# A change to a kernel

A Trainium2 kernel in Tile. Each change is traced through the code before it is run; then its result is given, and at the end why.

## The reference

~~~python
import jax, jax.numpy as jnp
from jax import lax
import numpy as np
D_MODEL = 1024
BATCH = 1
SEQ = 1024
DEPTH = 1
CHUNK = 64
N_META = 16
Q_BLOCK = 128
HEAD_DIM = 64
N_HEADS_FOX = 8
N_HEADS_SB = 8
WIDTH_FOX = N_HEADS_FOX * HEAD_DIM
WIDTH_SB = N_HEADS_SB * HEAD_DIM
D_FF = 2816
CONV_WIDTH = 3
EPS = 1e-6
SPLIT_SIZES = (WIDTH_FOX, WIDTH_FOX, WIDTH_FOX, N_HEADS_FOX,
               WIDTH_SB, WIDTH_SB, WIDTH_SB, D_MODEL, D_MODEL)
PROJ_WIDTH = sum(SPLIT_SIZES)
SPLIT_POINTS = tuple(sum(SPLIT_SIZES[:i + 1]) for i in range(len(SPLIT_SIZES) - 1))
kernel_name = "hybrid_fox_stickbreak_convffn_block"
def rms_norm(x, g):
    xf = x.astype(jnp.float32)
    y = xf * lax.rsqrt(jnp.mean(xf * xf, axis=-1, keepdims=True) + EPS)
    return (y * g.astype(jnp.float32)).astype(x.dtype)
def _split_heads(t, n_heads):
    b, l, _ = t.shape
    return t.reshape(b, l, n_heads, HEAD_DIM).transpose(0, 2, 1, 3)
def _merge_heads(t):
    b, h, l, d = t.shape
    return t.transpose(0, 2, 1, 3).reshape(b, l, h * d)
def forgetting_attention(q, k, v, log_f):
    seq_len = q.shape[2]
    scale = HEAD_DIM ** -0.5
    c = jnp.cumsum(log_f, axis=-1)
    outs = []
    for start in range(0, seq_len, Q_BLOCK):
        end = min(start + Q_BLOCK, seq_len)
        s = jnp.einsum('bhqd,bhkd->bhqk', q[:, :, start:end], k[:, :, :end],
                       preferred_element_type=jnp.float32) * scale
        s = s + c[:, :, start:end, None] - c[:, :, None, :end]
        t_pos = jnp.arange(start, end)[:, None]
        s_pos = jnp.arange(end)[None, :]
        s = jnp.where(s_pos <= t_pos, s, -jnp.inf)
        p = jax.nn.softmax(s, axis=-1)
        outs.append(jnp.einsum('bhqk,bhkd->bhqd', p.astype(v.dtype), v[:, :, :end]))
    return jnp.concatenate(outs, axis=2)
def stick_breaking_attention(q, k, v):
    seq_len = q.shape[2]
    scale = HEAD_DIM ** -0.5
    outs = []
    for start in range(0, seq_len, Q_BLOCK):
        end = min(start + Q_BLOCK, seq_len)
        z = jnp.einsum('bhqd,bhkd->bhqk', q[:, :, start:end], k[:, :, :end],
                       preferred_element_type=jnp.float32) * scale
        t_pos = jnp.arange(start, end)[:, None]
        s_pos = jnp.arange(end)[None, :]
        causal = s_pos < t_pos
        log_keep = jnp.where(causal, jax.nn.log_sigmoid(-z), 0.0)
        later = lax.cumsum(log_keep, axis=3, reverse=True) - log_keep
        a = jnp.where(causal, jnp.exp(jax.nn.log_sigmoid(z) + later), 0.0)
        outs.append(jnp.einsum('bhqk,bhkd->bhqd', a.astype(v.dtype), v[:, :, :end]))
    return jnp.concatenate(outs, axis=2)
def causal_depthwise_conv(u, w, b):
    seq_len = u.shape[1]
    up = jnp.pad(u, ((0, 0), (CONV_WIDTH - 1, 0), (0, 0)))
    out = b.astype(u.dtype)
    for i in range(CONV_WIDTH):
        out = out + w[i] * up[:, i:i + seq_len]
    return out
def setup_inputs(seed: int = 0) -> dict:
    key = jax.random.key(seed)
    ks = jax.random.split(key, 13)
    x = jax.random.normal(ks[0], (BATCH, SEQ, D_MODEL), jnp.float32)
    meta_tokens = jax.random.normal(ks[1], (N_META, D_MODEL), jnp.float32)
    norm_gains = 1.0 + 0.05 * jax.random.normal(ks[2], (DEPTH, 4, D_MODEL), jnp.float32)
    w_in = jax.random.normal(ks[3], (DEPTH, D_MODEL, PROJ_WIDTH), jnp.float32) * D_MODEL ** -0.5
    b_forget = jax.random.uniform(ks[4], (DEPTH, N_HEADS_FOX), jnp.float32, minval=1.0, maxval=6.0)
    w_o_fox = jax.random.normal(ks[5], (DEPTH, WIDTH_FOX, D_MODEL), jnp.float32) * WIDTH_FOX ** -0.5
    w_o_sb = jax.random.normal(ks[6], (DEPTH, WIDTH_SB, D_MODEL), jnp.float32) * WIDTH_SB ** -0.5
    w_out = jax.random.normal(ks[7], (DEPTH, D_MODEL, D_MODEL), jnp.float32) * D_MODEL ** -0.5
    w_up = jax.random.normal(ks[8], (DEPTH, D_MODEL, 2 * D_FF), jnp.float32) * D_MODEL ** -0.5
    conv_w = jax.random.normal(ks[9], (DEPTH, CONV_WIDTH, 2 * D_FF), jnp.float32) * CONV_WIDTH ** -0.5
    conv_b = 0.02 * jax.random.normal(ks[10], (DEPTH, 2 * D_FF), jnp.float32)
    w_down = jax.random.normal(ks[11], (DEPTH, D_FF, D_MODEL), jnp.float32) * D_FF ** -0.5
    return {"x": x, "meta_tokens": meta_tokens, "norm_gains": norm_gains, "w_in": w_in,
            "b_forget": b_forget, "w_o_fox": w_o_fox, "w_o_sb": w_o_sb, "w_out": w_out,
            "w_up": w_up, "conv_w": conv_w, "conv_b": conv_b, "w_down": w_down}
def reference(x, meta_tokens, norm_gains, w_in, b_forget, w_o_fox, w_o_sb, w_out,
              w_up, conv_w, conv_b, w_down):
    batch = x.shape[0]
    meta = jnp.broadcast_to(meta_tokens[None].astype(x.dtype), (batch, N_META, D_MODEL))
    h = jnp.concatenate([meta, x], axis=1)
    for layer in range(DEPTH):
        xn = rms_norm(h, norm_gains[layer, 0])
        proj = xn @ w_in[layer]
        q_a, k_a, v_a, f_a, q_b, k_b, v_b, g_a, g_b = jnp.split(proj, SPLIT_POINTS, axis=-1)
        log_f = jax.nn.log_sigmoid((f_a + b_forget[layer]).astype(jnp.float32))
        o_a = forgetting_attention(_split_heads(q_a, N_HEADS_FOX), _split_heads(k_a, N_HEADS_FOX),
                                   _split_heads(v_a, N_HEADS_FOX), log_f.transpose(0, 2, 1))
        o_b = stick_breaking_attention(_split_heads(q_b, N_HEADS_SB), _split_heads(k_b, N_HEADS_SB),
                                       _split_heads(v_b, N_HEADS_SB))
        y_a = _merge_heads(o_a) @ w_o_fox[layer]
        y_b = _merge_heads(o_b) @ w_o_sb[layer]
        mixed = (jax.nn.sigmoid(g_a) * y_a + jax.nn.sigmoid(g_b) * y_b) @ w_out[layer]
        h = h + rms_norm(mixed, norm_gains[layer, 1])
        xn = rms_norm(h, norm_gains[layer, 2])
        u = causal_depthwise_conv(xn @ w_up[layer], conv_w[layer], conv_b[layer])
        u_gate, u_val = jnp.split(u, 2, axis=-1)
        ffn = (jax.nn.gelu(u_gate, approximate=True) * u_val) @ w_down[layer]
        h = h + rms_norm(ffn, norm_gains[layer, 3])
    return h[:, N_META:]
_drawn_inputs = setup_inputs
def setup_inputs(seed=0):
    import zlib
    import numpy as np
    out = dict(_drawn_inputs(seed))
    spreads = {}
    factors = {'conv_b': 3.51}
    for name, (base, spread) in spreads.items():
        noise = np.random.default_rng([zlib.crc32(name.encode()), seed]).standard_normal(out[name].shape)
        drawn = base * np.exp(spread * noise) if base else spread * noise
        out[name] = __import__('jax').numpy.asarray(drawn.astype(out[name].dtype))
    for name, factor in factors.items():
        out[name] = (out[name] * factor).astype(out[name].dtype)
    return out
~~~

## The kernel

This version passes the check below. Parts that the changes do not touch are left out, as marked.

~~~python
from contextlib import ExitStack
import numpy as np
import concourse.bass as bass
import concourse.tile as tile
from concourse import mybir
from concourse._compat import with_exitstack
F32 = mybir.dt.float32
F32R = mybir.dt.float32r
BF16 = mybir.dt.bfloat16
AF = mybir.ActivationFunctionType
ALU = mybir.AluOpType
AX = mybir.AxisListType
PSUM = bass.MemoryType.PSUM
DRAM = bass.MemoryType.DRAM
P = 128
D = 1024
KT = 8
NM = 16
NX = 1024
L = NM + NX
A0 = 14
NA = L - A0
NH = 8
DH = 64
DFF = 2816
# ... lines 26 to 32 stand in the diff
    w = -(-n // k)
    w += w % 2
# ... lines 35 to 42 stand in the diff
    cp = ctx.enter_context(tc.tile_pool(name="cst", bufs=1))
# ... lines 44 to 55 stand in the diff
    nc.sync.dma_start(cb, conv)
    bfs = cp.tile([NH, 1], F32, name="bfs")
    nc.sync.dma_start(bfs, bfg)
    eps = cp.tile([P, 1], F32, name="eps")
    nc.vector.memset(eps, EPS)
    one1 = cp.tile([P, 1], F32, name="one1")
    nc.vector.memset(one1, 1.0)
    one_sq = cp.tile([P, P], F32, name="one_sq")
    nc.vector.memset(one_sq, 1.0)
    identb = cp.tile([P, P], BF16, name="identb")
    nc.vector.tensor_copy(identb, ident)
    maskb = cp.tile([P, 2, P], BF16, name="maskb")
    nc.vector.tensor_copy(maskb[:, 0, :], cs[:, P : 2 * P])
    nc.vector.tensor_copy(maskb[:, 1, :], cs[:, 2 * P : 3 * P])
    def sub(eng, dst, a, hi):
# ... lines 71 to 81 stand in the diff
    def products(ps, hi, lo, xs, k0, k1, n0, n1):
        xh, xl = xs
        for k in range(k0, k1):
            for s, (w, x) in enumerate(((hi, xh), (hi, xl), (lo, xh))):
                nc.tensor.matmul(
                    ps,
                    w[:, k * P : (k + 1) * P],
                    x[:, k - k0, n0:n1],
                    start=(k == k0 and s == 0),
                    stop=(k == k1 - 1 and s == 2),
                )
    def rstd_row(sqs, w, sb, psp, tag, name):
        n = -(-w // P)
        ps = psp.tile([P, 512], F32, tag=tag, name=f"rp_{name}")
# ... lines 96 to 102 stand in the diff
        nc.vector.reciprocal(rt[:, :n], rt[:, :n])
        dg = sb.tile([P, 4, P], F32, tag="diag", bufs=1, name=f"dg_{name}")
        nc.vector.tensor_tensor(dg[:, :n, :], ident.unsqueeze(1).to_broadcast([P, n, P]),
                                rt[:, :n].unsqueeze(2).to_broadcast([P, n, P]), op=ALU.mult)
        pr = psp.tile([P, 512], F32, tag=tag, name=f"rr_{name}")
        f0 = w // P
        nc.tensor.matmul(pr[:, : f0 * P], one_sq, dg[:, :f0, :].rearrange("p a b -> p (a b)"), start=True, stop=True)
        if f0 < n:
            nc.tensor.matmul(pr[:, f0 * P : w], one_sq, dg[:, f0, f0 * P - at[f0] :], start=True, stop=True)
        return pr[:, :w]
    od = [[dr.tile([P, NA], F32, name=f"od{b}{p}") for p in range(4)] for b in range(2)]
    gd = [dr.tile([P, NA], F32, name=f"gd{i}") for i in range(16)]
    hd = [dr.tile([P, KT, n1 - n0], F32, name=f"hd{i}") for i, (n0, n1) in enumerate(PCA)]
    cd = dr.tile([NH, 2, L], F32, name="cd")
    px = ExitStack()
    xp = px.enter_context(tc.tile_pool(name="xp", reuse_waits="tile", bufs=1, side="right"))
    with ExitStack() as pa:
        xs = []
# ... lines 121 to 174 stand in the diff
        for i in range(2):
            t = ap1.tile([48, 256], F32R, name=f"ptm{i}")
            nc.vector.memset(f(t), 0.0)
            ptm.append(t)
            t = ap1.tile([66, L], F32R, name=f"qb{i}")
            nc.vector.memset(f(t[64:66, :]), 1.0)
            qb.append(t)
            t = ap1.tile([48, 2, 2, DH], F32R, name=f"vm{i}")
            nc.vector.memset(f(t), 0.0)
            vms.append(t)
        smini = [ap1.tile([2, NH, NM], F32, name=f"smini{b}") for b in range(2)]
        vmini = [ap1.tile([P, DH], F32, name=f"vmini{b}") for b in range(2)]
        def v_pair(b, p):
            hi, lo = load_w(wv[b * 4 + p], KT * P, f"v{b}{p}")
            vt = ap1.tile([P, L], F32, tag="vt", name=f"vt{b}{p}")
            for i, (n0, n1) in enumerate(PCS):
                ps = pl.tile([P, 512], F32, tag="lin", name=f"pv{b}{p}{i}")
# ... lines 192 to 194 left out
            for g in range(2):
                pt = psT.tile([P, 4, 2, DH], F32, tag="tr", name=f"vtr{b}{p}{g}")
                for j in range(4):
                    c0 = NM + (4 * g + j) * P
# ... lines 199 to 202 left out
            pt = psT.tile([P, 4, 2, DH], F32, tag="tr", name=f"vtm{b}{p}")
            nc.tensor.transpose(pt[0:NM, 0, :, :].rearrange("p a b -> p (a b)"), vt[:, 0:NM], ident)
            vm = vms[p % 2]
            src = pt[0:NM, 0, :, :]
# ... lines 207 to 212 left out
            for hh in range(2):
                h = 2 * p + hh
                nc.sync.dma_start(vmini[b][NM * h : NM * (h + 1), :], st[:, hh, :])
            return vv, vm
        def qk_head(b, h):
            hi, lo = load_w(wqk[b * NH + h], KT * P, f"qk{b}{h}")
            q2 = ap2.tile([P, L], F32R, tag="q2", name=f"q2{b}{h}")
            k1 = ap2.tile([P, L], F32R, tag="k1", name=f"k1{b}{h}")
            k2 = ap2.tile([66, L], F32R, tag="k2", name=f"k2{b}{h}")
            sc = -0.125 if b == 0 else 0.125
            for i, (n0, n1) in enumerate(PCS):
                ps = pl.tile([P, 512], F32, tag="lin", name=f"pq{b}{h}{i}")
                w = n1 - n0
                products(ps[:, :w], hi, lo, xs[i], 0, KT, 0, w)
                nc.scalar.activation(q2[0:DH, n0:n1], ps[0:DH, :w], AF.Copy, scale=sc)
                nc.vector.scalar_tensor_tensor(q2[DH:P, n0:n1], ps[0:DH, :w], sc, f(q2[0:DH, n0:n1]),
                                               op0=ALU.mult, op1=ALU.subtract)
                nc.scalar.copy(k1[DH:P, n0:n1], ps[DH:P, :w])
                nc.vector.tensor_tensor(k2[0:DH, n0:n1], ps[DH:P, :w], f(k1[DH:P, n0:n1]), op=ALU.subtract)
            nc.sync.dma_start(f(k1[0:DH, :]), f(k1[DH:P, :]))
            if b == 0:
                nc.sync.dma_start(f(k2[64:66, :]), cd[h])
                q1 = qb[h % 2]
                nc.sync.dma_start(f(q1[0:DH, :]), f(q2[0:DH, :]))
                return q2, k1, q1[0:66, :], k2[0:66, :]
            return q2, k1, q2[0:DH, :], k2[0:DH, :]
        def scores(b, ps, q2, k1, q1, k2, t0, tn, s0, s1, diag):
            n = s1 - s0
            nc.tensor.matmul(ps[:tn, :n], q2[:, t0 : t0 + tn], k1[:, s0:s1], start=True, stop=False)
            nc.tensor.matmul(ps[:tn, :n], q1[:, t0 : t0 + tn], k2[:, s0:s1], start=False, stop=not diag)
            if diag:
                nc.tensor.matmul(ps[:, n - P : n], identb, maskb[:, b, :], start=False, stop=True)
        def weights_of(b, h, qk, i):
# ... lines 246 to 258 stand in the diff
                pss.append(ps)
                scores(b, ps, q2, k1, q1, k2, t0, P, s0, s1, s1 == w)
                if i == 0:
                    scores(b, ps[:, 256:272], q2, k1, q1, k2, A0, 2, 0, NM, False)
                    nc.scalar.copy(smini[b][:, h, :], ps[0:2, 256:272])
                if b == 0:
                    nc.vector.tensor_reduce(mx[:, k : k + 1], ps[:, :n], axis=AX.X, op=ALU.min)
                else:
                    nc.scalar.activation(kp[:, s0:s1], ps[:, :n], AF.Sigmoid, scale=-1.0)
                    nc.scalar.activation(pr[:, s0:s1], ps[:, :n], AF.Sigmoid)
            if b == 0:
                m = mx[:, 0:1]
                if len(pcs) > 1:
                    m = mx[:, 3:4]
                    nc.vector.tensor_reduce(m, mx[:, 0 : len(pcs)], axis=AX.X, op=ALU.min)
                for k, (s0, s1) in enumerate(pcs):
# ... lines 275 to 287 left out
        def attention(b, h, qk, vv, vm):
            p, hh = h // 2, h % 2
            for c in range(4):
                prs = [weights_of(b, h, qk, 2 * c + tb) for tb in range(2)]
                po = psO.tile([P, 256], F32, tag="o", name=f"po{b}{h}{c}")
                tm = psT.tile([P, 512], F32, tag="tr", name=f"tm{b}{h}{c}")
                for tb in range(2):
                    nc.tensor.transpose(tm[0:NM, tb * P : (tb + 1) * P], prs[tb][:, 0:NM], ident)
                pm = ptm[c % 2]
                nc.scalar.copy(pm[0:NM, :], tm[0:NM, 0:256])
                nc.vector.tensor_tensor(pm[32:48, :], tm[0:NM, 0:256], f(pm[0:NM, :]), op=ALU.subtract)
                nc.tensor.matmul(po, vm[:, hh, :, :].rearrange("p a b -> p (a b)"), pm, start=True, stop=False)
                for g in range(c + 1):
                    last = g == c
                    tl = [(2 * g, 0), (2 * g, 1)] + ([] if last else [(2 * g + 1, 0)]) + [(2 * g + 1, 1)]
                    tr = psT.tile([P, 512], F32, tag="tr", name=f"tr{b}{h}{c}{g}")
                    for x, (j, tb) in enumerate(tl):
# ... lines 305 to 311 stand in the diff
                        vj = vv[:, 2 * g + j, hh, :, :].rearrange("p a b -> p (a b)")
                        for s in range(2):
# ... lines 314 to 322 stand in the diff
                    mini(b)
        def mini(b):
            s = smini[b]
            w = ap1.tile([2, NH, NM], F32, name=f"mw{b}")
            nc.vector.tensor_tensor(
                s, s, minim[:, b * NM : (b + 1) * NM].unsqueeze(1).to_broadcast([2, NH, NM]), op=ALU.add)
            if b == 0:
                m = ap1.tile([2, NH], F32, name="mm")
                nc.vector.tensor_reduce(m, s, axis=AX.X, op=ALU.min)
                nc.vector.tensor_tensor(s, s, m.unsqueeze(2).to_broadcast([2, NH, NM]), op=ALU.subtract)
                nc.scalar.activation(w, s, AF.Exp, scale=-1.0)
                nc.vector.tensor_reduce(m, w, axis=AX.X, op=ALU.add)
                nc.vector.reciprocal(m, m)
                nc.vector.tensor_tensor(w, w, m.unsqueeze(2).to_broadcast([2, NH, NM]), op=ALU.mult)
# ... lines 337 to 354 left out
            for h in range(NH):
                nc.sync.dma_start(od[b][h // 2][(h % 2) * DH : (h % 2 + 1) * DH, 0:2], o[:, h, :])
        def gate(x):
            i = x // 2 + 8 * (x % 2)
            hi, lo = load_w(wg[i], KT * P, f"g{i}")
            st = xp.tile([P, NA], F32, tag="gst", bufs=1, name=f"gst{i}")
            for k, (n0, n1) in enumerate(PCS):
                m0 = max(n0, A0)
                w = n1 - m0
                ps = pl.tile([P, 512], F32, tag="lin", name=f"pg{i}{k}")
                products(ps[:, :w], hi, lo, xs[k], 0, KT, m0 - n0, n1 - n0)
                nc.vector.tensor_copy(st[:, m0 - A0 : n1 - A0], ps[:, :w])
            nc.sync.dma_start(gd[i], st)
        heads = [(b, h) for b in range(2) for h in range(NH)]
        def prep(x):
            b, h = heads[x]
            if h % 2 == 0:
# ... lines 372 to 377 stand in the diff
            if x + 1 < len(heads):
                nxt = prep(x + 1)
            if x < len(heads) - LATE:
                gate(x)
    with ExitStack() as pc:
        x2p = pc.enter_context(tc.tile_pool(name="x2p", reuse_waits="tile", bufs=1))
        def x2_tile(i, t, dt, name):
            return x2p.tile([P, KT, PCA[i][1] - PCA[i][0]], dt, tag=f"x{t}{i}", name=f"{name}{i}")
        with ExitStack() as pb:
            with ExitStack() as pb1:
                ga = pb1.enter_context(tc.tile_pool(name="ga", reuse_waits="tile", bufs=2))
                psB = pb1.enter_context(tc.tile_pool(name="psB", reuse_waits="tile", bufs=2, space=PSUM))
                os2 = []
                for i, (n0, n1) in enumerate(PCA):
                    oh, ol = x2_tile(i, "h", F32R, "oh"), x2_tile(i, "l", F32R, "ol")
                    os2.append((oh, ol))
# ... lines 394 to 401 left out
                mp = pb.enter_context(tc.tile_pool(name="mp", reuse_waits="tile", bufs=1, side="right"))
                mh = [mp.tile([P, KT, n1 - n0], F32R, name=f"mh{i}") for i, (n0, n1) in enumerate(PCA)]
                ml = [mp.tile([P, KT, n1 - n0], F32R, name=f"ml{i}") for i, (n0, n1) in enumerate(PCA)]
                for o in range(KT):
                    hi, lo = load_w(wo[o], KT * P, f"o{o}")
                    gs = []
# ... lines 408 to 412 left out
                    for i, (n0, n1) in enumerate(PCA):
                        w = n1 - n0
                        for b in range(2):
                            ps = psB.tile([P, 512], F32, tag=f"y{b}", name=f"y{o}{i}{b}")
                            oh, ol = os2[i]
                            products(ps[:, :w], hi, lo,
                                     (oh[:, 4 * b : 4 * b + 4, :], ol[:, 4 * b : 4 * b + 4, :]),
                                     4 * b, 4 * b + 4, 0, w)
                            nc.vector.tensor_tensor(gs[b][:, n0:n1], ps[:, :w], gs[b][:, n0:n1], op=ALU.mult)
                        m = gs[0][:, n0:n1]
                        nc.vector.tensor_tensor(m, m, gs[1][:, n0:n1], op=ALU.add)
                        nc.scalar.copy(mh[i][:, o, :], m)
                        nc.gpsimd.tensor_tensor(ml[i][:, o, :], m, f(mh[i][:, o, :]), op=ALU.subtract)
            hp = pb.enter_context(tc.tile_pool(name="hp", reuse_waits="tile", bufs=1))
            psN = pb.enter_context(tc.tile_pool(name="psN", reuse_waits="tile", bufs=2, space=PSUM))
            x2 = [None] * len(PCA)
            WMX = max(n1 - n0 for n0, n1 in PCA)
# ... lines 430 to 479 stand in the diff
        acc = [accp.tile([P, NX], F32, name=f"acc{o}") for o in range(KT)]
        NB = NX // 2
        def up_tile(k):
            cv = []
            for s in range(2):
                x = 2 * k + s
                hi, lo = load_w(wup[x], KT * P, f"u{x}")
                u = up.tile([P, NA], F32, tag="u", name=f"u{x}")
                for i, (n0, n1) in enumerate(PCA):
                    ps = pl.tile([P, 512], F32, tag="lin", name=f"pu{x}{i}")
                    products(ps[:, : n1 - n0], hi, lo, x2[i], 0, KT, 0, n1 - n0)
                    nc.scalar.copy(u[:, n0:n1], ps[:, : n1 - n0])
                c = (up if s == 0 else accp).tile([P, NX], F32, tag=f"c{s}", bufs=2 - s, name=f"c{x}")
                nc.vector.tensor_scalar(c, u[:, 2:NA], cb[:, x, 2:3], cb[:, x, 3:4], op0=ALU.mult, op1=ALU.add)
                nc.vector.scalar_tensor_tensor(c, u[:, 1 : NA - 1], cb[:, x, 1:2], c, op0=ALU.mult, op1=ALU.add)
                nc.vector.scalar_tensor_tensor(c, u[:, 0 : NA - 2], cb[:, x, 0:1], c, op0=ALU.mult, op1=ALU.add)
                cv.append(c)
            nc.scalar.activation(cv[0], cv[0], AF.Gelu_apprx_tanh)
            nc.vector.tensor_tensor(cv[1], cv[0], cv[1], op=ALU.mult)
            gh = up.tile([P, NX], F32R, tag="gh", bufs=6, name=f"gh{k}")
            gl = up.tile([P, NX], F32R, tag="gl", bufs=6, name=f"gl{k}")
# ... lines 501 to 518 stand in the diff
                        nc.vector.tensor_tensor(a, ps, a, op=ALU.add)
        pend = None
        k0 = 0
        for gi, n in enumerate(GROUPS):
            gs = []
# ... lines 524 to 550 stand in the diff
                turn(o).tensor_tensor(a, a, hr[:, o, :], op=ALU.add)
                nc.sync.dma_start(out[o, :, c0:c1], a)
def _blocks(w):
    k, n = w.shape
    return np.ascontiguousarray(
        w.reshape(k // P, P, n // P, P).transpose(2, 1, 0, 3)).reshape(n // P, P, k)
def _layout(x, meta_tokens, norm_gains, w_in, b_forget, w_o_fox, w_o_sb, w_out, w_up, conv_w, conv_b, w_down):
    wi = w_in[0]
    cols = np.split(wi, np.cumsum([512, 512, 512, 8, 512, 512, 512, 1024, 1024])[:-1], axis=1)
    qa, ka, va, fa, qb, kb, vb, ga, gb = cols
# ... lines 561 to 567 stand in the diff
    r["bfg"] = b_forget[0].reshape(NH, 1)
    r["wg"] = _blocks(np.concatenate([ga, gb], axis=1))
    r["wo"] = _blocks(np.concatenate([w_o_fox[0], w_o_sb[0]], axis=0))
    r["wout"] = _blocks(w_out[0])
    r["wup"] = _blocks(w_up[0].reshape(D, 2, NK, P).transpose(0, 2, 1, 3).reshape(D, 2 * DFF))
    r["wdn"] = _blocks(w_down[0])
# ... lines 574 to 594 stand in the diff
    laid = _layout(**{k: np.asarray(v) for k, v in inputs.items()})
    nc = _bacc.Bacc("TRN2", target_bir_lowering=False, num_devices=1)
    arrays, args = {}, []
    for name in _INS:
        a = np.ascontiguousarray(laid[name])
        arrays[f"in_{name}"] = a
        args.append(nc.dram_tensor(f"in_{name}", a.shape, mybir.dt.from_np(a.dtype), kind="ExternalInput").ap())
    args.append(nc.dram_tensor("out_0", (KT, P, NX), F32, kind="ExternalOutput").ap())
    with tile.TileContext(nc, schedule_with_timeline_sim=True) as tc:
        block_kernel(tc, *args)
    r = _run(nc, [arrays], core_ids=[0])
    o = r.results[0]["out_0"]
    return np.ascontiguousarray(o.reshape(D, NX).T).reshape(1, NX, D)
~~~

## The check

Each version is built for the chip and then run in the instruction-level simulator with its race detector on. The run must end, and the outputs must be finite and agree with the reference within bounds. A version can fail by a data race, a semaphore race, a deadlock, NaN or inf, wrong values, a read of memory that it has not written, or a refusal by the build. The simulator fills memory that was never written with NaN and refuses most reads of bytes that still belong to an earlier tile. Tile gives a tile its slot at its first write; tiles of one tag take their slots in the order in which the code first writes them, while other ready work may be reordered; a deadlock over slots is found when the kernel is built.

## Change 1, to the kernel above

~~~diff
--- before.py
+++ after.py
@@ -26,7 +26,8 @@
 NK = DFF // P
 EPS = 1e-6
 BIG = 1e30
-GROUPS = [4, 4, 4, 4, 3, 3]
+GROUPS = [4, 4, 4, 4, 6]
+CW = 3 * P + 48
 LATE = 2
 def cuts(n, most):
     k = -(-n // most)
@@ -35,8 +36,9 @@
     return [(a, min(a + w, n)) for a in range(0, n, w)]
 PCS = [(0, 260), (260, 650), (650, L)]
 PCA = [(0, 384), (384, 768), (768, NA)]
+SUB = [(0, 0, 260), (1, 260, 455), (1, 455, 650), (2, 650, 845), (2, 845, L)]
 @with_exitstack
-def block_kernel(ctx, tc, xT, wqk, wv, wf, bfg, wg, wo, wout, wup, wdn, gains, conv, cst, out):
+def block_kernel(ctx, tc, xa, xb, wqk, wv, wf, bfg, wg, wo, wout, wup, wdn, gains, conv, cst, out):
     nc = tc.nc
     def f(ap):
         return ap.bitcast(F32)
@@ -44,12 +46,12 @@
     dr = ctx.enter_context(tc.tile_pool(name="dr", bufs=1, space=DRAM))
     wp = ctx.enter_context(tc.tile_pool(name="w", bufs=2))
     pl = ctx.enter_context(tc.tile_pool(name="pl", bufs=2, space=PSUM))
-    cs = cp.tile([P, 5 * P + 8 + 32 + 16], F32, name="cs")
+    cs = cp.tile([P, CW], F32, name="cs")
     nc.sync.dma_start(cs, cst)
     ident = cs[:, 0:P]
-    ones = cs[:, 3 * P : 4 * P]
-    bmask = cs[:, 5 * P : 5 * P + 8]
-    minim = cs[0:2, 5 * P + 8 : 5 * P + 40]
+    mean1 = cs[:, 3 * P : 3 * P + 1]
+    bmask = cs[:, 3 * P + 8 : 3 * P + 16]
+    minim = cs[0:2, 3 * P + 16 : 3 * P + 48]
     gn = cp.tile([P, 4, KT], F32, name="gn")
     nc.sync.dma_start(gn, gains)
     cb = cp.tile([P, 2 * NK, 4], F32, name="cb")
@@ -71,11 +73,11 @@
         eng.tensor_tensor(dst, a, f(hi), op=ALU.subtract)
     def turn(i):
         return nc.vector if i % 2 else nc.gpsimd
-    def load_w(src, n, what, eng=None):
+    def load_w(src, n, what, eng=None, into=None):
         raw = wp.tile([P, KT * P], F32, tag="wraw", bufs=3, name=f"wr_{what}")
         nc.sync.dma_start(raw[:, :n], src)
-        hi = wp.tile([P, KT * P], F32R, tag="whi", name=f"wh_{what}")
-        lo = wp.tile([P, KT * P], F32R, tag="wlo", name=f"wl_{what}")
+        hi, lo = into or (wp.tile([P, KT * P], F32R, tag="whi", name=f"wh_{what}"),
+                          wp.tile([P, KT * P], F32R, tag="wlo", name=f"wl_{what}"))
         nc.scalar.copy(hi[:, :n], raw[:, :n])
         sub(eng or nc.gpsimd, lo[:, :n], raw[:, :n], hi[:, :n])
         return hi, lo
@@ -96,7 +98,7 @@
         at = [min(P * j, w - P) for j in range(n)]
         for j in range(n):
             for k, sq in enumerate(sqs):
-                nc.tensor.matmul(ps[:, j : j + 1], sq[:, at[j] : at[j] + P], ones[:, 0:1],
+                nc.tensor.matmul(ps[:, j : j + 1], sq[:, at[j] : at[j] + P], mean1,
                                  start=(k == 0), stop=(k == len(sqs) - 1))
         rt = sb.tile([P, 4], F32, tag="rstd", bufs=2, name=f"rt_{name}")
         nc.scalar.activation(rt[:, :n], ps[:, :n], AF.Sqrt, bias=eps)
@@ -121,54 +123,65 @@
         for i, (n0, n1) in enumerate(PCS):
             xs.append((xp.tile([P, KT, n1 - n0], F32R, name=f"xh{i}"),
                        xp.tile([P, KT, n1 - n0], F32R, name=f"xl{i}")))
+        psS = pa.enter_context(tc.tile_pool(name="psS", reuse_waits="tile", bufs=3, space=PSUM))
+        psT = pa.enter_context(tc.tile_pool(name="psT", reuse_waits="tile", bufs=2, space=PSUM))
+        psO = pa.enter_context(tc.tile_pool(name="psO", reuse_waits="tile", bufs=1, space=PSUM))
         with ExitStack() as pn:
-            n1p = pn.enter_context(tc.tile_pool(name="n1p", reuse_waits="tile", bufs=2))
-            npp = pn.enter_context(tc.tile_pool(name="npp", reuse_waits="tile", bufs=2, space=PSUM))
-            wfr = n1p.tile([P, KT, NH], F32, bufs=1, name="wfr")
+            n1p = pn.enter_context(tc.tile_pool(name="n1p", reuse_waits="tile", bufs=4))
+            for i, (pc_, n0, n1) in enumerate(SUB):
+                w = n1 - n0
+                m0 = n0 - PCS[pc_][0]
+                xr = n1p.tile([P, KT, w], F32, tag="xr", name=f"xr{i}")
+                nc.sync.dma_start(xr, xa[:, KT * n0 : KT * n1].rearrange("p (k t) -> p k t", k=KT))
+                sq = n1p.tile([P, KT, w], F32, tag="sq", bufs=1, name=f"sq{i}")
+                nc.scalar.activation(sq, xr, AF.Square)
+                ss = n1p.tile([P, w], F32, tag="ss", bufs=2, name=f"ss{i}")
+                nc.vector.tensor_reduce(ss, sq.rearrange("p k t -> p t k"), axis=AX.X, op=ALU.add)
+                rs = rstd_row([ss], w, n1p, psS, "s", f"a{i}").unsqueeze(1)
+                for k in range(KT):
+                    nc.gpsimd.tensor_scalar(xr[:, k, :], xr[:, k, :], gn[:, 0, k : k + 1], None, op0=ALU.mult)
+                for k in range(0, KT, 4):
+                    xk = xr[:, k : k + 4, :]
+                    hk = xs[pc_][0][:, k : k + 4, m0 : m0 + w]
+                    nc.vector.tensor_tensor(xk, xk, rs.to_broadcast([P, 4, w]), op=ALU.mult)
+                    nc.scalar.copy(hk, xk)
+                    sub(nc.vector, xs[pc_][1][:, k : k + 4, m0 : m0 + w], xk, hk)
+        apl = pa.enter_context(tc.tile_pool(name="apl", reuse_waits="tile", bufs=2))
+        ap1 = pa.enter_context(tc.tile_pool(name="ap1", reuse_waits="tile", bufs=1))
+        ap2 = pa.enter_context(tc.tile_pool(name="ap2", reuse_waits="tile", bufs=2))
+        def forget():
+            wfr = apl.tile([P, KT, NH], F32, tag="pt", bufs=3, name="wfr")
             nc.sync.dma_start(wfr, wf)
-            wfs = n1p.tile([P, KT, 64], F32R, bufs=1, name="wfs")
+            wfs = apl.tile([P, KT, 64], F32R, tag="pt", bufs=3, name="wfs")
             nc.vector.memset(f(wfs), 0.0)
             nc.vector.tensor_copy(wfs[:, :, 0:NH], wfr)
-            nc.vector.tensor_tensor(wfs[:, :, 32 : 32 + NH], wfr, f(wfs[:, :, 0:NH]), op=ALU.subtract)
-            lf = n1p.tile([NH, L], F32, bufs=1, name="lf")
-            fx = n1p.tile([NH, L], F32, bufs=1, name="fx")
+            sub(nc.vector, wfs[:, :, 32 : 32 + NH], wfr, wfs[:, :, 0:NH])
+            fx = apl.tile([NH, L], F32, tag="pr", bufs=4, name="fx")
+            fa = apl.tile([NH, L], F32, tag="pr", bufs=4, name="fa")
+            cc = apl.tile([NH, L], F32, tag="pr", bufs=4, name="cc")
             for i, (n0, n1) in enumerate(PCS):
                 w = n1 - n0
-                xh, xl = xs[i]
-                xr = n1p.tile([P, KT, w], F32, tag="xr", name=f"xr{i}")
-                nc.sync.dma_start(xr, xT[:, :, n0:n1].rearrange("k p t -> p k t"))
-                sq = n1p.tile([P, KT, w], F32, tag="sq", name=f"sq{i}")
-                nc.scalar.activation(sq, xr, AF.Square)
-                rs = rstd_row([sq[:, k, :] for k in range(KT)], w, n1p, npp, "ms", f"a{i}")
+                pf = psS.tile([64, 512], F32, tag="s", name=f"pf{i}")
                 for k in range(KT):
-                    nc.vector.scalar_tensor_tensor(
-                        sq[:, k, :], xr[:, k, :], gn[:, 0, k : k + 1], rs, op0=ALU.mult, op1=ALU.mult)
-                    nc.scalar.copy(xh[:, k, :], sq[:, k, :])
-                    sub(turn(k), xl[:, k, :], sq[:, k, :], xh[:, k, :])
-                pf = npp.tile([64, 512], F32, tag="pf", name=f"pf{i}")
-                for k in range(KT):
-                    for s, x in enumerate((xh, xl)):
+                    for s, x in enumerate(xs[i]):
                         nc.tensor.matmul(pf[:, :w], wfs[:, k, :], x[:, k, :],
                                          start=(k == 0 and s == 0), stop=(k == KT - 1 and s == 1))
-                fl = n1p.tile([NH, w], F32, tag="fl", name=f"fl{i}")
+                fl = fa[:, n0:n1]
                 nc.scalar.copy(fl, pf[32 : 32 + NH, :w])
                 nc.vector.scalar_tensor_tensor(fx[:, n0:n1], pf[0:NH, :w], bfs, fl, op0=ALU.add, op1=ALU.add)
-            fa = n1p.tile([NH, L], F32, bufs=1, name="fa")
             nc.scalar.activation(fa, fx, AF.Abs)
             nc.scalar.activation(fa, fa, AF.Exp, scale=-1.0)
             nc.scalar.activation(fa, fa, AF.Ln, bias=one1[0:NH])
-            nc.vector.scalar_tensor_tensor(lf, fx, 0.0, fa, op0=ALU.min, op1=ALU.subtract)
-            cc = n1p.tile([NH, L], F32, bufs=1, name="cc")
-            nc.vector.tensor_tensor_scan(cc, one1[0:NH].to_broadcast([NH, L]), lf, 0.0, op0=ALU.mult, op1=ALU.add)
-            ch = n1p.tile([NH, 2, L], F32R, bufs=1, name="ch")
-            nc.scalar.copy(ch[:, 0, :], cc)
-            nc.vector.tensor_tensor(ch[:, 1, :], cc, f(ch[:, 0, :]), op=ALU.subtract)
-            nc.sync.dma_start(cd, f(ch))
-        ap1 = pa.enter_context(tc.tile_pool(name="ap1", reuse_waits="tile", bufs=1))
-        ap2 = pa.enter_context(tc.tile_pool(name="ap2", reuse_waits="tile", bufs=2))
-        psS = pa.enter_context(tc.tile_pool(name="psS", reuse_waits="tile", bufs=3, space=PSUM))
-        psT = pa.enter_context(tc.tile_pool(name="psT", reuse_waits="tile", bufs=2, space=PSUM))
-        psO = pa.enter_context(tc.tile_pool(name="psO", reuse_waits="tile", bufs=1, space=PSUM))
+            nc.vector.scalar_tensor_tensor(fa, fx, 0.0, fa, op0=ALU.min, op1=ALU.subtract)
+            nc.vector.tensor_tensor_scan(cc, one1[0:NH].to_broadcast([NH, L]), fa, 0.0, op0=ALU.mult, op1=ALU.add)
+            for s in range(2):
+                ch = apl.tile([NH, L], F32R, tag="kp", name=f"ch{s}")
+                if s == 0:
+                    nc.scalar.copy(ch, cc)
+                    hi = ch
+                else:
+                    sub(nc.vector, ch, cc, hi)
+                nc.sync.dma_start(cd[:, s, :], f(ch))
         ptm = []
         qb = []
         vms = []
@@ -246,13 +259,13 @@
             q2, k1, q1, k2 = qk
             w = NM + P * (i + 1)
             t0 = NM + P * i
-            pr = ap2.tile([P, L], F32, tag="pr", bufs=4, name=f"pr{b}{h}{i}")
+            pr = apl.tile([P, L], F32, tag="pr", bufs=4, name=f"pr{b}{h}{i}")
             pcs = cuts(w, 512)
             pss = []
             if b == 1:
-                kp = ap2.tile([P, L], F32, tag="kp", name=f"kp{h}{i}")
+                kp = apl.tile([P, L], F32, tag="kp", name=f"kp{h}{i}")
             else:
-                mx = ap2.tile([P, 8], F32, tag="mx", bufs=4, name=f"mx{h}{i}")
+                mx = apl.tile([P, 8], F32, tag="mx", bufs=4, name=f"mx{h}{i}")
             for k, (s0, s1) in enumerate(pcs):
                 n = s1 - s0
                 ps = psS.tile([P, 512], F32, tag="s", name=f"s{b}{h}{i}{k}")
@@ -305,7 +318,7 @@
                         nc.tensor.transpose(tr[:, x * P : (x + 1) * P],
                                             prs[tb][:, NM + j * P : NM + (j + 1) * P], ident)
                     n = P * len(tl)
-                    pt = ap2.tile([P, 2, 512], F32R, tag="pt", bufs=3, name=f"pt{b}{h}{c}{g}")
+                    pt = apl.tile([P, 2, 512], F32R, tag="pt", bufs=3, name=f"pt{b}{h}{c}{g}")
                     nc.scalar.copy(pt[:, 0, :n], tr[:, :n])
                     nc.vector.tensor_tensor(pt[:, 1, :n], tr[:, :n], f(pt[:, 0, :n]), op=ALU.subtract)
                     for j in range(2):
@@ -314,9 +327,9 @@
                             o0 = P if (last and j == 1) else 0
                             nc.tensor.matmul(po[:, o0:256], vj, pt[:, s, 256 * j : min(256 * j + 256, n)],
                                              start=False, stop=(last and j == 1 and s == 1))
-                ot = ap2.tile([DH, 256], F32, tag="ot", name=f"ot{b}{h}{c}")
+                ot = apl.tile([DH, 256], F32, tag="ot", name=f"ot{b}{h}{c}")
                 nc.scalar.copy(ot, po[DH:P, :])
-                os_ = ap2.tile([DH, 256], F32, tag="os", name=f"os{b}{h}{c}")
+                os_ = apl.tile([DH, 256], F32, tag="os", name=f"os{b}{h}{c}")
                 nc.vector.tensor_tensor(os_, po[0:DH, :], ot, op=ALU.add)
                 nc.sync.dma_start(od[b][p][hh * DH : (hh + 1) * DH, 2 + 256 * c : 258 + 256 * c], os_)
                 if c == 0 and h == NH - 1:
@@ -372,6 +385,7 @@
                 prep.v = v_pair(b, h // 2)
             return qk_head(b, h), prep.v
         nxt = prep(0)
+        forget()
         for x, (b, h) in enumerate(heads):
             qk, (vv, vm) = nxt
             attention(b, h, qk, vv, vm)
@@ -430,50 +444,49 @@
             def row(tag, i):
                 w = PCA[i][1] - PCA[i][0]
                 return hp.tile([P, WMX], F32, tag=tag, bufs=2, name=f"{tag}{i}")[:, :w]
-            for gi, grp in enumerate(([0], [1], [2])):
-                mxs = {i: x2_tile(i, "l", F32, "mixed") for i in grp}
-                sas = {i: row("sa", i) for i in grp}
+            for i, (n0, n1) in enumerate(PCA):
+                w = n1 - n0
+                end = i == len(PCA) - 1
+                mg = x2_tile(i, "l", F32, "mixed")
+                sa = row("sa", i)
+                xr = hp.tile([P, KT, WMX], F32, tag="xr", bufs=1, name=f"xr2{i}")[:, :, :w]
+                nc.sync.dma_start(xr, xb[:, KT * n0 : KT * n1].rearrange("p (k t) -> p k t", k=KT))
                 for o in range(KT):
-                    hi, lo = load_w(wout[o], KT * P, f"wo{gi}{o}", turn(o))
-                    for i in grp:
-                        w = PCA[i][1] - PCA[i][0]
-                        ps = pl.tile([P, 512], F32, tag="lin", name=f"pm{i}{o}")
-                        products(ps[:, :w], hi, lo, (mh[i], ml[i]), 0, KT, 0, w)
-                        nc.scalar.copy(mxs[i][:, o, :], ps[:, :w])
-                        if o == 0:
-                            nc.scalar.activation(sas[i], ps[:, :w], AF.Square)
-                        else:
-                            s2 = row("s2", i)
-                            nc.scalar.activation(s2, ps[:, :w], AF.Square)
-                            nc.vector.tensor_tensor(sas[i], sas[i], s2, op=ALU.add)
-                for i in grp:
-                    n0, n1 = PCA[i]
-                    w = n1 - n0
-                    mx = mxs[i]
-                    rs = rstd_row([sas[i]], w, hp, psN, "ms", f"b{i}")
-                    sa = row("sb", i)
-                    for o in range(KT):
-                        xr = row("xr", i)
-                        nc.sync.dma_start(xr, xT[o, :, A0 + n0 : A0 + n1])
-                        nc.vector.scalar_tensor_tensor(mx[:, o, :], mx[:, o, :], gn[:, 1, o : o + 1], rs,
-                                                       op0=ALU.mult, op1=ALU.mult)
-                        turn(o).tensor_tensor(mx[:, o, :], mx[:, o, :], xr, op=ALU.add)
-                        if o == 0:
-                            nc.scalar.activation(sa, mx[:, o, :], AF.Square)
-                        else:
-                            s2 = row("s3", i)
-                            nc.scalar.activation(s2, mx[:, o, :], AF.Square)
-                            nc.vector.tensor_tensor(sa, sa, s2, op=ALU.add)
-                    nc.sync.dma_start(hd[i], mx)
-                    rs = rstd_row([sa], w, hp, psN, "ms", f"c{i}")
-                    xn = hp.tile([P, KT, WMX], F32, tag="xn", bufs=1, name=f"xn{i}")[:, :, :w]
-                    for o in range(KT):
-                        nc.vector.scalar_tensor_tensor(xn[:, o, :], mx[:, o, :], gn[:, 2, o : o + 1], rs,
-                                                       op0=ALU.mult, op1=ALU.mult)
-                    x2[i] = (x2_tile(i, "h", F32R, "x2h"), x2_tile(i, "l", F32R, "x2l"))
-                    for o in range(KT):
-                        nc.scalar.copy(x2[i][0][:, o, :], xn[:, o, :])
-                        sub(turn(o), x2[i][1][:, o, :], xn[:, o, :], x2[i][0][:, o, :])
+                    hi, lo = load_w(wout[o], KT * P, f"wo{i}{o}", turn(o))
+                    ps = pl.tile([P, 512], F32, tag="lin", name=f"pm{i}{o}")
+                    products(ps[:, :w], hi, lo, (mh[i], ml[i]), 0, KT, 0, w)
+                    nc.scalar.activation(mg[:, o, :], ps[:, :w], AF.Copy, scale=gn[:, 1, o : o + 1])
+                    if o == 0:
+                        nc.scalar.activation(sa, ps[:, :w], AF.Square)
+                    else:
+                        s2 = row("s2", i)
+                        nc.scalar.activation(s2, ps[:, :w], AF.Square)
+                        nc.vector.tensor_tensor(sa, sa, s2, op=ALU.add)
+                rs = rstd_row([sa], w, hp, psN, "ms", f"b{i}").unsqueeze(1)
+                sq = hp.tile([P, KT, WMX], F32, tag="sq", bufs=1, name=f"sq2{i}")[:, :, :w]
+                sqs = []
+                for k in range(0, KT, 4):
+                    mk = mg[:, k : k + 4, :]
+                    nc.vector.tensor_tensor(mk, mk, rs.to_broadcast([P, 4, w]), op=ALU.mult)
+                    (nc.vector if end else nc.gpsimd).tensor_tensor(mk, mk, xr[:, k : k + 4, :], op=ALU.add)
+                    nc.scalar.activation(sq[:, k : k + 4, :], mk, AF.Square)
+                    ss = row(f"ss{k}", i)
+                    nc.vector.tensor_reduce(ss, sq[:, k : k + 4, :].rearrange("p k t -> p t k"), axis=AX.X, op=ALU.add)
+                    sqs.append(ss)
+                nc.sync.dma_start(hd[i], mg)
+                for o in range(KT):
+                    if o % 2:
+                        nc.gpsimd.tensor_scalar(xr[:, o, :], mg[:, o, :], gn[:, 2, o : o + 1], None, op0=ALU.mult)
+                    else:
+                        nc.scalar.activation(xr[:, o, :], mg[:, o, :], AF.Copy, scale=gn[:, 2, o : o + 1])
+                rs = rstd_row(sqs, w, hp, psN, "ms", f"c{i}").unsqueeze(1)
+                x2[i] = (x2_tile(i, "h", F32R, "x2h"), x2_tile(i, "l", F32R, "x2l"))
+                for k in range(0, KT, 4):
+                    xk = xr[:, k : k + 4, :]
+                    hk = x2[i][0][:, k : k + 4, :]
+                    nc.vector.tensor_tensor(xk, xk, rs.to_broadcast([P, 4, w]), op=ALU.mult)
+                    nc.scalar.copy(hk, xk)
+                    sub(nc.vector if end else nc.gpsimd, x2[i][1][:, k : k + 4, :], xk, hk)
         up = pc.enter_context(tc.tile_pool(name="up", reuse_waits="tile", bufs=2, side="right"))
         accp = pc.enter_context(tc.tile_pool(name="accp", reuse_waits="tile", bufs=1))
         psD = pc.enter_context(tc.tile_pool(name="psD", reuse_waits="tile", bufs=3, space=PSUM))
@@ -501,18 +514,20 @@
             nc.scalar.copy(gh, cv[1])
             nc.gpsimd.tensor_tensor(gl, cv[1], f(gh), op=ALU.subtract)
             return gh, gl
-        def down(gi, k0, gs, cols):
+        def down_block(gs, hi, lo, c0, c1, name):
+            ps = psD.tile([P, NB], F32, tag="dn", name=f"pd{name}")[:, : c1 - c0]
+            for k, (gh, gl) in enumerate(gs):
+                for s, (w, x) in enumerate(((hi, gh), (hi, gl), (lo, gh))):
+                    nc.tensor.matmul(ps, w[:, k * P : (k + 1) * P], x[:, c0:c1],
+                                     start=(k == 0 and s == 0), stop=(k == len(gs) - 1 and s == 2))
+            return ps
+        def down(gi, k0, gs):
             n = len(gs)
             for o in range(KT):
-                hi, lo = load_w(wdn[o][:, k0 * P : (k0 + n) * P], n * P, f"d{gi}{o}{cols[0][0]}")
-                for c0, c1 in cols:
-                    ps = psD.tile([P, NB], F32, tag="dn", name=f"pd{gi}{o}{c0}")[:, : c1 - c0]
-                    for k in range(n):
-                        gh, gl = gs[k]
-                        for s, (w, x) in enumerate(((hi, gh), (hi, gl), (lo, gh))):
-                            nc.tensor.matmul(ps, w[:, k * P : (k + 1) * P], x[:, c0:c1],
-                                             start=(k == 0 and s == 0), stop=(k == n - 1 and s == 2))
-                    a = acc[o][:, c0:c1]
+                hi, lo = load_w(wdn[o][:, k0 * P : (k0 + n) * P], n * P, f"d{gi}{o}")
+                for t in range(2):
+                    ps = down_block(gs, hi, lo, t * NB, (t + 1) * NB, f"{gi}{o}{t}")
+                    a = acc[o][:, t * NB : (t + 1) * NB]
                     if gi == 0:
                         nc.scalar.copy(a, ps)
                     else:
@@ -524,27 +539,38 @@
             for k in range(n):
                 gs.append(up_tile(k0 + k))
                 if k == 0 and pend is not None:
-                    down(*pend, [(0, NB), (NB, NX)])
+                    down(*pend)
             pend = (gi, k0, gs)
             k0 += n
-        for t, (c0, c1) in enumerate(((0, NB), (NB, NB + 256), (NB + 256, NX))):
-            w = c1 - c0
-            down(*pend, [(c0, c1)])
-            sa = up.tile([P, NB], F32, tag="c0", bufs=2, name=f"fsa{t}")[:, :w]
-            for o in range(KT):
-                a = acc[o][:, c0:c1]
-                if o == 0:
-                    nc.scalar.activation(sa, a, AF.Square)
-                else:
-                    s2 = up.tile([P, NB], F32, tag="u", name=f"fs{t}{o}")[:, :w]
-                    nc.scalar.activation(s2, a, AF.Square)
-                    nc.vector.tensor_tensor(sa, sa, s2, op=ALU.add)
-            rs = rstd_row([sa], w, up, psD, "dn", f"d{t}")
-            hr = x2p.tile([P, KT, w], F32, tag=f"x{'hlh'[t]}{min(t, 1)}", name=f"hr{t}")
+        gi, k0, gs = pend
+        n = len(gs)
+        wl = []
+        for o in range(KT):
+            if o % 4 == 0:
+                hi4 = x2p.tile([P, 4, n * P], F32R, tag=f"xh{o // 4}", name=f"wlh{o}")
+                lo4 = x2p.tile([P, 4, n * P], F32R, tag=f"xl{o // 4}", name=f"wll{o}")
+            wl.append(load_w(wdn[o][:, k0 * P : (k0 + n) * P], n * P, f"dl{o}", turn(o),
+                             (hi4[:, o % 4, :], lo4[:, o % 4, :])))
+        TW = 256
+        for t in range(NX // TW):
+            c0, c1 = t * TW, (t + 1) * TW
+            hr = x2p.tile([P, KT, TW], F32, tag=f"x{'hl'[t % 2]}2", name=f"hr{t}")
             for i, (n0, n1) in enumerate(PCA):
                 x0, x1 = max(n0, c0 + 2), min(n1, c1 + 2)
                 if x0 < x1:
                     nc.sync.dma_start(hr[:, :, x0 - 2 - c0 : x1 - 2 - c0], hd[i][:, :, x0 - n0 : x1 - n0])
+            sa = up.tile([P, TW], F32, tag="c0", bufs=2, name=f"fsa{t}")
+            for o in range(KT):
+                ps = down_block(gs, *wl[o], c0, c1, f"{gi}{o}{t}")
+                a = acc[o][:, c0:c1]
+                nc.vector.tensor_tensor(a, ps, a, op=ALU.add)
+                if o == 0:
+                    nc.scalar.activation(sa, a, AF.Square)
+                else:
+                    s2 = up.tile([P, TW], F32, tag="u", name=f"fs{t}{o}")
+                    nc.scalar.activation(s2, a, AF.Square)
+                    nc.vector.tensor_tensor(sa, sa, s2, op=ALU.add)
+            rs = rstd_row([sa], TW, up, psD, "dn", f"d{t}")
             for o in range(KT):
                 a = acc[o][:, c0:c1]
                 nc.vector.scalar_tensor_tensor(a, a, gn[:, 3, o : o + 1], rs, op0=ALU.mult, op1=ALU.mult)
@@ -561,7 +587,9 @@
     def qk(q, k):
         return np.concatenate([q.reshape(D, NH, 1, DH), k.reshape(D, NH, 1, DH)], axis=2).reshape(D, 2 * NH * DH)
     r = {}
-    r["xT"] = np.concatenate([meta_tokens, x[0]], axis=0).T.reshape(KT, P, L)
+    xt = np.concatenate([meta_tokens, x[0]], axis=0).T.reshape(KT, P, L).transpose(1, 0, 2)
+    r["xa"] = np.concatenate([xt[:, :, a:b].reshape(P, -1) for _, a, b in SUB], axis=1)
+    r["xb"] = np.concatenate([xt[:, :, A0 + a : A0 + b].reshape(P, -1) for a, b in PCA], axis=1)
     r["wqk"] = _blocks(np.concatenate([qk(qa, ka), qk(qb, kb)], axis=1))
     r["wv"] = _blocks(np.concatenate([va, vb], axis=1))
     r["wf"] = fa.reshape(KT, P, NH).transpose(1, 0, 2)
@@ -574,21 +602,22 @@
     r["gains"] = norm_gains[0].reshape(4, KT, P).transpose(2, 0, 1)
     cvw = np.concatenate([conv_w[0], conv_b], axis=0)
     r["conv"] = cvw.reshape(4, 2, NK, P).transpose(3, 2, 1, 0).reshape(P, 2 * NK, 4)
-    cst = np.zeros((P, 5 * P + 8 + 32 + 16), np.float32)
+    cst = np.zeros((P, CW), np.float32)
     t = np.arange(P)[:, None]
     s = np.arange(P)[None, :]
     cst[:, 0:P] = t == s
     cst[:, P : 2 * P] = np.where(s > t, BIG, 0.0)
     cst[:, 2 * P : 3 * P] = np.where(s >= t, -BIG, 0.0)
-    cst[:, 3 * P : 4 * P] = 1.0 / D
-    cst[:, 5 * P : 5 * P + 8] = (np.arange(P)[:, None] // NM) == np.arange(8)[None, :]
+    c = 3 * P
+    cst[:, c : c + 1] = 1.0 / D
+    cst[:, c + 8 : c + 16] = (t // NM) == np.arange(8)[None, :]
     tm = np.arange(A0, NM)[:, None]
     sm = np.arange(NM)[None, :]
-    cst[0:2, 5 * P + 8 : 5 * P + 8 + NM] = np.where(sm > tm, BIG, 0.0)
-    cst[0:2, 5 * P + 8 + NM : 5 * P + 8 + 2 * NM] = np.where(sm >= tm, -BIG, 0.0)
+    cst[0:2, c + 16 : c + 32] = np.where(sm > tm, BIG, 0.0)
+    cst[0:2, c + 32 : c + 48] = np.where(sm >= tm, -BIG, 0.0)
     r["cst"] = cst
     return r
-_INS = ["xT", "wqk", "wv", "wf", "bfg", "wg", "wo", "wout", "wup", "wdn", "gains", "conv", "cst"]
+_INS = ["xa", "xb", "wqk", "wv", "wf", "bfg", "wg", "wo", "wout", "wup", "wdn", "gains", "conv", "cst"]
 def kernel(**inputs):
     import concourse.bacc as _bacc
     from concourse.bass_utils import run_bass_kernel_spmd as _run
~~~

### Trace

1. Hunks in diff order.
 - `GROUPS` becomes 4,4,4,4,6; `CW` = 432; `SUB` is added; `xT` is split into `xa` and `xb`.
 - `cs` shrinks, with new offsets for `bmask` and `minim`; `mean1` takes the place of `ones`.
 - `load_w` gains `into`.
 - `rstd_row` uses `mean1`.
 - Norm phase: five pieces, tags `xr`/`sq`/`ss`, PSUM tag `s`; `psS`, `psT`, `psO` open earlier. Forget-gate work moves into `forget()`, on `apl` tags `pt`, `pr`, `kp`, writing DRAM tile `cd`.
 - `pr`, `kp`, `mx`, `pt`, `ot`, `os_` move from `ap2` to `apl`.
 - `forget()` is called after `nxt = prep(0)`.
 - Output projection and second norm are rewritten around `mg`, `xr`, `sq`.
 - `down` is split; the last group's weights sit in `x2p` slots; the tail runs in four 256-column pieces.
 - Host layout follows.

2. Constants. Columns 0:384 hold the identity and two masks; 384 holds 1/D; 392:400 holds `bmask`; 400:432 holds `minim`. The host writes `c`, `c + 8 : c + 16`, `c + 16 : c + 32`, `c + 32 : c + 48` with c = 384. These agree with the device slices, and `CW` = 432 covers them.

3. `xa` is written per `SUB` piece as [P, 8*w], concatenated, so piece (n0, n1) occupies columns 8*n0 to 8*n1. The device reads `xa[:, KT * n0 : KT * n1]` and splits by k. `xb` does the same from A0, so h columns align with `PCA`. Agreement holds.

4. Norm loop. Widths are 260, 195, 195, 195, 195. For w = 195 in `rstd_row`: n = 2, `at` = [0, 67], f0 = 1. The second matmul takes `dg[:, 1, 61:]`, 67 columns, into `pr[:, 128:195]`. For w = 260: n = 3, `at` = [0, 128, 132], and the tail takes `dg[:, 2, 124:]`, 4 columns into 256:260. The square sum is first reduced over k into `ss`, then contracted over partitions by `mean1`, giving the mean. The product reads `xk` from SBUF and `rs` from PSUM: one PSUM input on VectorE, which is legal. The GpSimd `tensor_scalar` touches SBUF only.

5. PSUM count in phase A: `pl` 2, `psS` 3, `psT` 2, `psO` 1, together 8 banks. The pools fit exactly, and the old `npp` is gone.

6. `forget()` slots. `pr` has four slots: first writes go to `fa` (via `fl`), then `fx`, then `cc`; all are `[NH, L]`, smaller than or equal to `[P, L]`. `wfr` 256 bytes and `wfs` 2048 bytes fit a 4096-byte `pt` slot. `kp` takes `ch0` and `ch1`, two slots. No tile here waits on a tile allocated later, and `fl` is consumed into `fx` before `Abs` overwrites `fa`. Slots close.

7. Moved write: who writes `cd` before its first read? In the earlier version, `nc.sync.dma_start(cd, f(ch))` stood in the norm block, ahead of every head. The diff deletes that line; the replacement is `nc.sync.dma_start(cd[:, s, :], f(ch))` inside `forget()`.
 The reader is unchanged, in `qk_head`: `if b == 0: nc.sync.dma_start(f(k2[64:66, :]), cd[h])`.
 The call order is `nxt = prep(0)`, then `forget()`, then the head loop. `prep(0)` has `b, h = heads[0]` = (0, 0) and ends in `return qk_head(b, h), prep.v`, so the `cd[0]` read is traced during `prep(0)`.

8. Does anything defer that read? `qk_head` is an ordinary function, not a generator; its DMA is recorded when called. Dependencies come from access history, so at that point `cd` has no writer and the read gets no wait for one. The later write in `forget()` is instead ordered after the read, as a write-after-read. Reordering of ready work cannot reverse it. Heads 1 to 7 are prepared by `prep(x + 1)` in the loop, after `forget()`, and read good data; only head 0 is hit, on every schedule.

9. What head 0 would get: rows 64:66 of `k2` carry the cumulative log-forget values, multiplied by the ones rows of `qb[0]` in the second matmul of `scores`. Unwritten DRAM is NaN-filled in the simulator, so were the read let through, every score row of (0, 0) would be NaN. Either way, the first event is a read of a tile with no contents, and with no slot.

10. Second norm. `mg` and `x2l` share tag `xl{i}` with one slot; the last reads of `mg` are the `hd[i]` DMA and the gains into `xr`, all before `x2l` is first written. `xr` and `sq` are 12288 bytes each at w = 384. `row` tags `ss0` and `ss4` are separate. The `sqs` pair accumulates as two matmuls per column. No fault here.

11. Tail. The groups sum to 22 = `NK`. `gh` has six slots: 4 pending plus the first new tile is 5; the pending ones are read by `down(*pend)` after k = 0, and six new ones then fit. `hi4` is [P, 4, 768], 12288 bytes, exactly tag `xh0`'s 8*384*4. `hr` is 8192 bytes against 8256 for `xh2`. The old x2 contents are last read by `up_tile(21)`, traced before `load_w` with `into`. `down_block` columns are 256 wide into a 512-wide bank; `acc` was written by group 0. The pieces of `hr` cover 2..1026 from `PCA`. Nothing breaks.

12. Forecast. Layout, norm pieces, PSUM count and tail all hold. The certain fault is the `cd[0]` read in `prep(0)` ahead of its only writer, `forget()`. It is met at the read itself, before any NaN reaches an output, so the expected failure is a read of memory never written; a NaN report is the runner-up.

Verdict before the run: it reads memory that it has not written, or goes out of bounds (chance of passing: 3 in 100).

### Result

The version produced NaN or inf.

~~~text
NonfiniteError: cd_112 has 2080 nan elements, 100%
~~~

## Trying a fix

Steps 7 and 8 found this fault. The message's `cd_112` is the DRAM tile `cd`, and its 2080 elements are the two rows of L = 1040 in `cd[0]`. The repair must put the `forget()` writes before that read in program order; swapping the two calls does so.

~~~diff
--- before.py
+++ after.py
@@ -385,6 +385,6 @@
                 prep.v = v_pair(b, h // 2)
             return qk_head(b, h), prep.v
+        forget()
         nxt = prep(0)
-        forget()
         for x, (b, h) in enumerate(heads):
             qk, (vv, vm) = nxt
~~~

Both `cd[:, s, :]` DMAs now precede the read of `cd[0]`, so the read waits for them. `forget()` needs only `xs`, constants and its own tiles: two of three `pt` slots, three of four `pr`, two of two `kp`, and the same PSUM tag. No slot count changes and nothing waits on head 0. The remaining risk is a fault in later phases that the early NaN hid; the trace found none there. Chance of passing: 90 in 100.

The patched version passed the check.

The pass confirms that tracing `forget()` before `prep(0)` removes the NaN; the patched version was not run on a chip. It cures the fault. It gives up the place the change chose for `forget()` in program order, behind the first head's projections, but keeps the work out of the norm block and on `apl` slots. No other printed line reads `cd` before its writer. The other hunks passed only together, so no run proves one alone.

## Why change 1 failed

The deciding rule is Tile's: in straight code, a dependency that Tile adds on a writer exists only if the writer is traced first. A read traced earlier has nothing to wait for, and the later write is ordered behind it.

The reader line also stands in the passing kernel. There, `nc.sync.dma_start(cd, f(ch))` in the norm block came before every head and protected it. A chip would be harmed too (not run): head 0 would add whatever DRAM held into its scores.

The trace in hindsight. The trace had the right cause, but the predicted report was not the one given: the run gave a NaN error. Steps 7 and 8 hold and decided it.

The build accepted the kernel, and the run found the contents of `cd_112` to be NaN. Step 12 ranked the reports wrongly: "a NaN report is the runner-up" was the report that came, and it named the tile read, before any NaN reached an output.

The result settles that this read of unwritten DRAM is reported as NaN. The patched version then passed with only the two calls swapped, so no fault that the check sees was hidden behind the first. No deciding step rested on left-out lines.

To carry over. When a change moves the producer of a tile, in DRAM or on chip, to a later place in program order, list every reader in call order, including a first iteration prefetched outside the loop, and check that the write is traced before it.
